# A change to a kernel

A Trainium2 kernel in raw Bass. Each change is traced through the code before it is run; then its result is given, and at the end why.

## The inputs

From the reference program:

~~~python
D_MODEL = 1024
BATCH = 1
SEQ = 1024
DEPTH = 1
DN_HEADS = 8
DN_HEAD_DIM = 64
DN_WIDTH = DN_HEADS * DN_HEAD_DIM
DN_CONV = 3
DN_CHUNK = 64
ATT_GROUPS = ((128, 1), (512, 4), (2048, 16))
N_GROUPS = 3
ATT_HEADS_PER_GROUP = 8
ATT_HEAD_DIM = 64
ATT_HEADS = N_GROUPS * ATT_HEADS_PER_GROUP
ATT_WIDTH = ATT_HEADS * ATT_HEAD_DIM
ATT_OUT_WIDTH = ATT_HEADS_PER_GROUP * ATT_HEAD_DIM
ATT_BLOCK = 64
ALIBI_MAX = 8.0
D_FF = 2816
FFN_CONV = 3
IN_PROJ_SIZES = (3 * DN_WIDTH, DN_WIDTH, 2 * DN_HEADS, 2 * DN_HEADS,
                 ATT_WIDTH, ATT_WIDTH, ATT_WIDTH, D_MODEL, D_MODEL)
D_IN_PROJ = 3 * DN_WIDTH + DN_WIDTH + 4 * DN_HEADS + 3 * ATT_WIDTH + 2 * D_MODEL
EPS = 1e-6
NEG_INF = -1e30
PLE_DIM = 256
NORM_EPS = 1e-6
S5_WIDTH = 512
S5_GROUP = 16
S5_GROUPS = S5_WIDTH // S5_GROUP
S5_STATE = 64
S5_DT_MIN = 1e-3
S5_DT_MAX = 1e-1
LRU_WIDTH = 1280
LRU_HEADS = 10
LRU_HEAD_DIM = LRU_WIDTH // LRU_HEADS
LRU_C = 8.0
CONV_WIDTH = 4
_drawn_inputs = setup_inputs
def setup_inputs(seed=0):
    out = dict(first_inputs(seed))
    for name, value in second_inputs(seed + 1).items():
        if name != "x":
            out[name + "_2"] = value
    return out
def setup_inputs(seed=0):
    import zlib
    import numpy as np
    out = dict(_drawn_inputs(seed))
    spreads = {}
    factors = {'attn_q_norm_w': 8.0,
     'attn_k_norm_w': 8.0,
     's5_a_re_2': 200.0,
     'lru_b_a_2': 50.268,
     'lru_b_x_2': 30.011,
     's5_a_im_2': 36.632,
     's5_log_dt_2': 39.192,
     's5_b_re_2': 49.44,
     's5_b_im_2': 50.256,
     's5_c_re_2': 50.496,
     's5_c_im_2': 49.784}
    for name, (base, spread) in spreads.items():
        noise = np.random.default_rng([zlib.crc32(name.encode()), seed]).standard_normal(out[name].shape)
        drawn = base * np.exp(spread * noise) if base else spread * noise
        out[name] = __import__('jax').numpy.asarray(drawn.astype(out[name].dtype))
    for name, factor in factors.items():
        out[name] = (out[name] * factor).astype(out[name].dtype)
    return out
~~~

## The kernel

This version passes the check below. Parts that the changes do not touch are left out, as marked.

~~~python
from contextlib import ExitStack
import numpy as np
import concourse.bass as bass
from concourse import mybir
F32 = mybir.dt.float32
F32R = mybir.dt.float32r
ALU = mybir.AluOpType
ACT = mybir.ActivationFunctionType
AXX = mybir.AxisListType.X
ds = bass.ds
P = 128
T = 1024
H = T // 2
D = 1024
KD = D // P
# ... lines 16 to 18 left out
NG = 3
# ... lines 20 to 126 left out
def program(nc, a, out):
    with ExitStack() as ctx:
# ... lines 129 to 136 left out
        def at(name, kb, shape, dt=F32):
            assert kb * KB + int(np.prod(shape[1:])) * 4 <= 207 * KB, name
            return nc.alloc_sbuf_tensor_at(name, shape, dt, offset=base + int(kb * KB))
# ... lines 140 to 142 left out
        MX = at("MX", 96, [P, KD, T])
# ... lines 144 to 155 left out
        IDENT, ONES, BLK = con("ident"), con("ones"), con("blk")
        DP = [ctx.enter_context(nc.psum_tensor(f"DP{i}", [P, T], F32)) for i in range(2)]
        B45 = ctx.enter_context(nc.psum_tensor("B45", [P, T], F32))
        B67 = ctx.enter_context(nc.psum_tensor("B67", [P, T], F32))
# ... lines 160 to 171 left out
        def load(sp, b, src, row=None):
# ... lines 173 to 268 left out
        SQ = [at(f"SQ{i}", S0 + 4 * i, [P, T]) for i in range(2)]
# ... lines 270 to 300 left out
        def norm_turn(pe, c):
            pe.wait_ge(rs_ready, c.root + 3)
            for t in range(KD):
                tr = pe.transpose(B45[:, P * t:P * t + P], SQ[0][:, P * t:P * t + P], IDENT)
            tr.then_inc(rs_sum, 1)
# ... lines 306 to 348 left out
        VR, ASQ = at("VR", S0 + 8, [P, T]), at("ASQ", S0 + 12, [P, T])
        VZ = at("VZ", S0 + 16, [P, 10, 2, P])
        SS = [at(f"SS{i}", S0 + 26 + 2 * i, [P, 2, 256]) for i in range(2)]
        PP = [at(f"PP{i}", S0 + 30 + 2 * i, [P, 2, 256]) for i in range(2)]
# ... lines 353 to 359 left out
        BANK = [x[:, i * H:i * H + H] for x in (DP[0], DP[1], B45, B67) for i in range(2)]
        SPS, PTP, PVP, SUMS = BANK[4:6], BANK[6], BANK[7][:, 0:P], BANK[7][:, 256:256 + 4 * NT]
# ... lines 362 to 409 left out
        BANKS = [DP[0], DP[1], B45, B67]
        PAIRS = [B45, B67]
        def attn_pe(pe):
# ... lines 413 to 422 left out
            def turn(i, t):
# ... lines 424 to 428 left out
                for h in range(2):
                    for c, (_, o) in enumerate(chunks):
                        d = P * (h * len(chunks) + c)
                        tr = pe.transpose(PTP[:, d:d + P], PP[t % 2][:, h, o:o + P], IDENT)
                tr.then_inc(pt_ready, 1)
# ... lines 434 to 449 left out
            def turn_v(i):
                pe.wait_ge(vr_ready, i + 1)
                for j in range(NT):
                    tr = pe.transpose(DP[att_block(i, 2).slot][:, P * j:P * j + P], value_view(i % NG, j), IDENT)
                tr.then_inc(vt_ready, 1)
# ... lines 455 to 464 left out
            def spread_k(i):
                pe.wait_ge(rkb_ready, i + 1)
                pe.wait_ge(kraw_ready, i + 1)
                for c in range(NT):
                    tr = pe.transpose(DP[att_block(i, 1).slot][:, P * c:P * c + P], ASQ[:, P * c:P * c + P], IDENT)
                tr.then_inc(spread_ready, 1)
# ... lines 471 to 496 left out
            def stats(n):
# ... lines 498 to 504 left out
                for t in range(NT):
                    tr = pe.transpose(PAIRS[n % 2][0:8, P * t:P * t + P], stat[:, g, t, :], IDENT)
                tr.then_inc(st_t, 1)
# ... lines 508 to 772 left out
        def pool_sums(pool, p):
            for g in (1, 2):
                pool.wait_ge(wb_used, NG * p + g + 1)
                if g == 2:
                    pool.wait_ge(og_sum, 2 * p + 1)
                pool.tensor_tensor(OG[0][:, p, :], OG[0][:, p, :], OG[g][:, p, :], ALU.add).then_inc(og_sum, 1)
        SG = [at(f"SG{i}", S0 + 4 * i, [P, T]) for i in range(2)]
        sg_ready, sg_used, mx_done = sem("sg_ready"), sem("sg_used"), sem("mx_done")
        def mix_pe(pe, name):
            with pe.Fori(0, 8) as m:
                product(pe, Block(name, m, 0), XH, XL)
                product(pe, Block(name, m, 1), YH, YL)
        def mix_act(act, name, done):
            with act.Fori(0, 8) as m:
                b = Block(name, m, 0)
                act.wait_ge(mm_done, b.n + 1)
                act.wait_ge(sg_used, m + done)
                act.activation(SG[0][:, :], DP[b.slot][:, :], ACT.Sigmoid).then_inc(sg_ready, 1)
                act.wait_ge(sg_ready, m + (done + 1))
                act.sem_inc(psum_free[b.slot], 1)
        def mix_dve(dve, name, done, add, first):
            with dve.Fori(0, 8) as m:
                b = Block(name, m, 1)
                dve.wait_ge(mm_done, b.n + 1)
                dve.wait_ge(sg_ready, m + (done + 1))
                o = MX[:, ds(m, 1), :].rearrange("p a n -> p (a n)")
                if add:
                    dve.tensor_tensor(SG[1][:, :], SG[0][:, :], DP[b.slot][:, :], ALU.mult).then_inc(sg_used, 1)
                    dve.wait_ge(sg_used, m + (done + 1))
                    dve.tensor_tensor(o, o, SG[1][:, :], ALU.add).then_inc(mx_done, 1)
                else:
                    dve.tensor_tensor(o, SG[0][:, :], DP[b.slot][:, :], ALU.mult).then_inc(sg_used, 1)
                    dve.wait_ge(sg_used, m + (done + 1))
                    dve.sem_inc(mx_done, 1)
                dve.wait_ge(mx_done, m + (done + 1))
                dve.sem_inc(psum_free[b.slot], 1)
        KQ = at("KQ", 64, [P, 2, T])
        OA = at("OA", 80, [P, NPAIR, T])
        DQ = [[at(f"DQ{v}{e}", 96 + 8 * v + 4 * e, [P, 2, 2, 2, P]) for e in range(2)] for v in range(2)]
        AA = [[at(f"AA{v}{e}", 112 + 4 * v + 2 * e, [P, 2, 2, P]) for e in range(2)] for v in range(2)]
        XX = [[at(f"XX{v}{e}", 120 + 4 * v + 2 * e, [P, 2, 2, P]) for e in range(2)] for v in range(2)]
        YY = [[at(f"YY{v}{e}", S0 + 38 + 4 * v + 2 * e, [P, 2, 2, P]) for e in range(2)] for v in range(2)]
        CM, SB = at("CM", S0, [P, 6, 2, 64]), at("SB", S0 + 3, [P, 2, P])
        CUM, ABN = at("CUM", S0 + 4, [P, 5, 2, NT, 8]), at("ABN", S0 + 6.5, [P, NT, 48])
        RB = [at(f"RB{e}", S0 + 8 + 2 * e, [P, 2, 2, P]) for e in range(2)]
        PM = [at(f"PM{e}", S0 + 12 + e, [P, 2, 2, 64]) for e in range(2)]
        TMP, V1, V2, OQ = (at(n, S0 + 14 + i, [P, 2, 2, 64]) for i, n in enumerate(("TMP", "V1", "V2", "OQ")))
        KN = at("KN", S0 + 18, [P, NT, P])
        VB = at("VB", S0 + 22, [P, 2, NT, P])
        OD, OSQ = at("OD", S0 + 30, [P, NT, P]), at("OSQ", S0 + 34, [P, NT, P])
        PSC = at("PSC", S0 + 46, [P, 3, 2, NT, 2])
        RK = [at(f"RK{i}", S0 + 46.375 + 0.125 * i, [P, 2, NT, 2]) for i in range(2)]
        EGT = at("EGT", S0 + 46.625, [P, 2 * NT, NPAIR])
        SS16 = at("SS16", S0 + 46.875, [P, 2 * NT])
        VT, CVT = at("VT", 116, [P, T]), at("CVT", 124, [P, T])
        DSQ = at("DSQ", S0 + 38, [P, T])
        mx_dram = nc.dram_tensor("mx_dram", [P, KD, T], F32, kind="Internal").ap()
        AB = at("AB", 96, [48, T])
        AB1, AB2 = at("AB1", 100, [16, T]), at("AB2", 104, [16, T])
        NEA = at("NEA", 108, [16, 1])
        PT_X, PT_U, PT_E = BANK[0:2], BANK[2:4], BANK[4:6]
        PT_V, PT_S = BANK[6], BANK[7]
        cm_in, mx_out = once("cm_in"), once("mx_out")
        mx_in = [once(f"mx_in{i}") for i in range(4)]
        ab_set, ab_act, ab_dve, abt, abn_ready, cum_ps, cum_act, cum_dve = (once(n) for n in (
            "ab_set", "ab_act", "ab_dve", "abt", "abn_ready", "cum_ps", "cum_act", "cum_dve"))
        cv_mid, cv_dve, cv_silu, dsq_ready, ss_ready, rt_ready, rk_ready, z_ready = (once(n) for n in (
            "cv_mid", "cv_dve", "cv_silu", "dsq_ready", "ss_ready", "rt_ready", "rk_ready", "z_ready"))
        k_turned, kn_ready, v_turned, vb_ready, st_zero = (once(n) for n in (
            "k_turned", "kn_ready", "v_turned", "vb_ready", "st_zero"))
        rb_ready, r_ready, ex_ready, e_ready, g_ready, dec_ready, a_turned, aa_ready, x0_part, x0_ready, x_turned, \
            y0_ready = (once(n) for n in ("rb_ready", "r_ready", "ex_ready", "e_ready", "g_ready", "dec_ready",
                                          "a_turned", "aa_ready", "x0_part", "x0_ready", "x_turned", "y0_ready"))
        lp_ready, lpm_ready, lxt_ready, lx_ready, lu_ready, ly_ready = ([once(f"{n}{e}") for e in range(2)] for n in (
            "lp_ready", "lpm_ready", "lxt_ready", "lx_ready", "lu_ready", "ly_ready"))
        ks_ready, qs_ready, tmp_ready, oq_ready, v_ps, v1_ready, v2_ready, ds_ready, qkv_ready, st_ready, oqs_ready, \
            o_done = (once(n) for n in ("ks_ready", "qs_ready", "tmp_ready", "oq_ready", "v_ps", "v1_ready", "v2_ready",
                                        "ds_ready", "qkv_ready", "st_ready", "oqs_ready", "o_done"))
        o_sq, o_red, o_w, o_root, o_scale, o_norm, o_turned, oa_done = (once(n) for n in (
            "o_sq", "o_red", "o_w", "o_root", "o_scale", "o_norm", "o_turned", "oa_done"))
        NL = 6
        NGRP = NPAIR * NT
        def grp(n):
            return n // NT, n % NT, n % 2, n // 2 % 2
        def chunk(s, d):
            return 7 - s if d else s
        def toks(s, d):
            return slice(P * chunk(s, d), P * chunk(s, d) + P)
        def updates(n):
            return n // NT * 7 + n % NT
        def twice(v):
            return v.rearrange("p (a k) -> p a k", a=1).broadcast_to([P, 2, P])
        def part(x, l, t):
            return x.rearrange("p (m t b) -> p t m b", t=2, b=2 << l)[:, t]
        def halves(y, l):
            b = 2 << l
            whole = y[:, :, :, :]
            row = whole.ap[0]
            return bass.AP(whole.tensor, whole.offset + b, ap=[[row[0], row[1]], [2 * P - b, 2], [2 * b, P // b], [1, b]])
        def turn_of(n, d):
            return n // 2 * 4 + 2 * d + n % 2 + 1
        def half(i):
            return slice(64 * i, 64 * i + 64)
        def beta(p):
            return ABN[:, :, 32:48].rearrange("p c (d h) -> p d c h", d=2)[:, :, :, 2 * p:2 * p + 2]
        def mx_spill(sp, m):
            sp.wait_ge(gb_done, m + 1)
            sp.dma_start(mx_dram[:, m, :], GB[m][:, :]).then_inc(mx_out, 16)
        def mx_fill(sp):
            sp.wait_ge(mx_out, 128)
            sp.wait_ge(qkv_ready, NGRP - 2)
            sp.dma_start(MX[:, 0:2, :], mx_dram[:, 0:2, :]).then_inc(mx_in[0], 16)
            for e in range(2):
                sp.wait_ge(lu_ready[e], 16 * NL)
            sp.dma_start(MX[:, 4:6, :], mx_dram[:, 4:6, :]).then_inc(mx_in[2], 16)
            sp.dma_start(MX[:, 6:8, :], mx_dram[:, 6:8, :]).then_inc(mx_in[3], 16)
            sp.wait_ge(qkv_ready, NGRP)
            sp.dma_start(MX[:, 2:4, :], mx_dram[:, 2:4, :]).then_inc(mx_in[1], 16)
        def out_block(m):
            return Block("attnout", m // 2, m % 2)
        def attnout_pe(pe):
            def ab_turn(k):
                if k == 2:
                    pe.wait_ge(ab_act, 5)
                    pe.wait_ge(ab_dve, 2)
                    for c in range(NT):
                        tr = pe.transpose(B45[:, 48 * c:48 * c + 48], AB[:, P * c:P * c + P], IDENT[0:48, 0:48])
                    tr.then_inc(abt, 1)
            def cum_sums(k):
                if k == 2:
                    pe.wait_ge(abn_ready, 1)
                    for kind in range(2):
                        for d in range(2):
                            o = H + (2 * kind + d) * 64
                            mm = pe.matmul(B45[:, o:o + 64].rearrange("p (c h) -> p c h", h=8),
                                           con("ones") if kind else con("tri", d, P), ABN[:, :, 8 * d:8 * d + 8],
                                           start=True, stop=True)
                    mm.then_inc(cum_ps, 1)
            for m in range(8):
                product(pe, out_block(m), YHB, YL, None if m else lambda k: ((yh_ready, k + 1), (yl_ready, k + 1)),
                        within={3: ab_turn, 5: cum_sums}.get(m))
        def attnout_act(act):
            act.wait_ge(abt, 1)
            act.activation(ABN[:, :, :].rearrange("p c n -> p (c n)"), B45[:, 0:48 * NT], ACT.Copy).then_inc(
                abn_ready, 1)
            act.wait_ge(cum_ps, 1)
            act.activation(CUM[:, 0].rearrange("p d c h -> p (d c h)"), B45[:, H:H + P], ACT.Copy).then_inc(cum_act, 1)
            act.activation(CUM[:, 3].rearrange("p d c h -> p (d c h)"), B45[:, H + P:H + 256], ACT.Exp).then_inc(
                cum_act, 1)
            act.activation(CUM[:, 4].rearrange("p d c h -> p (d c h)"), B45[:, H:H + P], ACT.Exp).then_inc(cum_act, 1)
            act.wait_ge(cum_dve, 1)
            act.activation(CUM[:, 2], CUM[:, 2], ACT.Exp).then_inc(cum_act, 1)
        def attnout_dve(dve):
            dve.wait_ge(og_sum, 2 * NPAIR)
            dve.memset(AB[:, :], 0.0).then_inc(ab_set, 1)
            for m in range(8):
# ... lines 929 to 951 left out
        def delta_pe(pe):
            def scan1(n):
                p, s, e, v = grp(n)
                if s:
                    pe.wait_ge(st_ready, updates(n))
                else:
                    pe.wait_ge(st_zero, p + 1)
                    pe.wait_ge(vb_ready, p + 1)
                for d in range(2):
                    mm = pe.matmul(PT_S[:, P * d:P * d + P], KQ[:, 0, toks(s, d)], SB[:, d, :], start=True, stop=True)
                mm.then_inc(ks_ready, 1)
                if n:
                    pe.wait_ge(o_done, n)
                for d in range(2):
                    mm = pe.matmul(PT_V[:, P * d:P * d + P], KQ[:, 1, toks(s, d)], SB[:, d, :], start=True, stop=True)
                mm.then_inc(qs_ready, 1)
            def scan2(n):
                p, s, e, v = grp(n)
                pe.wait_ge(ly_ready[e], NL * (n // 2 + 1))
                pe.wait_ge(tmp_ready, n + 1)
                pe.wait_ge(oq_ready, n + 1)
                for d in range(2):
                    for h in range(2):
                        o = 256 + P * d + 64 * h
                        mm = pe.matmul(PT_V[:, o:o + 64], YY[v][e][:, d, h, :], TMP[:, d, h, :], start=True, stop=True)
                mm.then_inc(v_ps, 1)
            def scan3(n):
                p, s, e, v = grp(n)
                if s < 7:
                    pe.wait_ge(v2_ready, updates(n) + 1)
                    for d in range(2):
                        mm = pe.matmul(PT_S[:, 256 + P * d:256 + P * d + P], KN[:, chunk(s, d), :],
                                       V2[:, d].rearrange("p h n -> p (h n)"), start=True, stop=True)
                    mm.then_inc(ds_ready, 1)
                pe.wait_ge(v1_ready, n + 1)
                for d in range(2):
                    for h in range(2):
                        o = P * d + 64 * h
                        mm = pe.matmul(PT_V[:, o:o + 64], DQ[v][e][:, d, h, 1, :], V1[:, d, h, :], start=True, stop=True)
                mm.then_inc(qkv_ready, 1)
            def spread_g(n):
                p, s, e, v = grp(n)
                pe.wait_ge(rb_ready, n + 1)
                if n >= 2:
                    pe.wait_ge(y0_ready, n - 1)
                else:
                    pe.wait_ge(cum_dve, 4)
                for d in range(2):
                    mm = pe.matmul(PT_E[e][:, 256 * d:256 * d + 256], ONES, RB[e][:, d].rearrange("p h n -> p (h n)"),
                                   start=True, stop=True)
                mm.then_inc(r_ready, 1)
            def gram(n, d):
                p, s, e, v = grp(n)
                if d == 0:
                    pe.wait_ge(ex_ready, n // 2 * 2 + 2)
                    if s < 2:
                        pe.wait_ge(cv_silu, 3 * p + 2)
                else:
                    pe.wait_ge(dec_ready, turn_of(n + 1, 0))
                for i in range(2):
                    for h in range(2):
                        r = slice(64 * h, 64 * h + 64)
                        mm = pe.matmul(PT_E[h][:, 256 * i:256 * i + 256].rearrange("p (a n) -> p a n", a=2),
                                       KQ[r, 0, toks(s + i, d)], KQ[r, :, toks(s + i, d)], start=True, stop=True)
                mm.then_inc(g_ready, 1)
            def turn_a(n):
                p, s, e, v = grp(n)
                pe.wait_ge(dec_ready, turn_of(n // 2 * 2 + 1, 1))
                for d in range(2):
                    for h in range(2):
                        o = P * (2 * d + h)
                        tr = pe.transpose(PT_E[e][:, o:o + P], DQ[v][e][:, d, h, 0, :], IDENT)
                tr.then_inc(a_turned, 1)
            def turn_x0(n):
                p, s, e, v = grp(n)
                pe.wait_ge(x0_ready, n + 1)
                for d in range(2):
                    for h in range(2):
                        o = P * (2 * d + h)
                        tr = pe.transpose(PT_E[e][:, o:o + P], XX[v][e][:, d, h, :], IDENT)
                tr.then_inc(x_turned, 1)
            def times_a(n, l):
                p, s, e, v = grp(n)
                if l == 0:
                    pe.wait_ge(y0_ready, n + 1)
                if n // 2 * NL + l:
                    pe.wait_ge(ly_ready[e], n // 2 * NL + l)
                for h in range(2):
                    for d in range(2):
                        o = 64 * (2 * d + h)
                        if l == NL - 1:
                            r, c = half(1 - d), half(d)
                            mm = pe.matmul(PT_U[e][c, o:o + 64], AA[v][e][r, d, h, c], YY[v][e][r, d, h, r],
                                           start=True, stop=True)
                        else:
                            mm = pe.matmul(PT_U[e][:, o:o + 64].rearrange("p (m b) -> p m b", b=2 << l),
                                           AA[v][e][:, d, h, :], part(YY[v][e][:, d, h, :], l, 1 - d),
                                           start=True, stop=True)
                mm.then_inc(lp_ready[e], 1)
            def turn_y(n, l):
                p, s, e, v = grp(n)
                if n // 2 * 5 + l > 1:
                    pe.wait_ge(lx_ready[e], n // 2 * 5 + l - 1)
                for d in range(2):
                    for h in range(2):
                        o = P * (2 * d + h)
                        tr = pe.transpose(PT_X[e][:, o:o + P], YY[v][e][:, d, h, :], IDENT)
                tr.then_inc(lxt_ready[e], 1)
            def times_x(n, l):
                p, s, e, v = grp(n)
# ... lines 1062 to 1071 left out
            def turn_o(p):
# ... lines 1073 to 1075 left out
                for c in range(NT):
                    tr = pe.transpose(B67[:, P * c:P * c + P], OD[:, c, :], IDENT)
                tr.then_inc(o_turned, 1)
# ... lines 1079 to 1103 left out
            def scans_last(p):
                b = NT * p - 1
                def hook(k):
# ... lines 1107 to 1110 left out
                    if k == 6:
# ... lines 1112 to 1114 left out
                        for c in range(NT):
                            tr = pe.transpose(B67[:, P * c:P * c + P], KQ[:, 0, P * c:P * c + P], IDENT)
                        tr.then_inc(k_turned, 1)
# ... lines 1118 to 1127 left out
            def during_z(p):
                def hook(k):
                    if p and k == 0:
                        turn_o(p - 1)
                    if k == 2:
                        gram(NT * p, 1)
                    if k == 4:
                        turn_a(NT * p)
                    if k == 5:
                        turn_a(NT * p + 1)
                    if k == 7:
                        pe.wait_ge(cv_silu, 3 * p + 3)
                        if p:
                            pe.wait_ge(oa_done, p)
                        else:
                            pe.wait_ge(rt_ready, 2)
                        for c in range(NT):
                            tr = pe.transpose(B67[:, P * c:P * c + P], VT[:, P * c:P * c + P], IDENT)
                        tr.then_inc(v_turned, 1)
                return hook
            def between(p, m, q):
                if m:
                    a = NT * p + 2 * m - 2
                    if q == 0:
                        scan1(a)
                    if q == 1:
                        scan2(a)
                    if q == 2:
                        scan3(a)
                    if q == 3:
                        scan1(a + 1)
                    if q == 4:
                        scan2(a + 1)
                    if q == 5:
                        scan3(a + 1)
                if m < 3:
                    n = NT * p + 2 * m + 2
                    if q == 0:
# ... lines 1166 to 1176 stand in the diff
                        turn_x0(n)
                    if q == 11:
                        turn_x0(n + 1)
            for p in range(NPAIR):
                if p:
                    for e in range(2):
                        pe.wait_ge(lx_ready[e], 5 * 4 * p)
                product(pe, Block("dn", p, 0), XH, XL, within=scans_first(p))
                if p:
                    for e in range(2):
                        pe.wait_ge(ly_ready[e], NL * 4 * p)
                product(pe, Block("dn", p, 1), XH, XL, within=scans_last(p))
                product(pe, Block("dn", p, 2), XH, XL, within=during_v(p))
                product(pe, Block("dn", p, 3), XH, XL, within=during_z(p))
                turn_x0(NT * p)
                turn_x0(NT * p + 1)
                freed(pe, Block("dn", p, 2))
                freed(pe, Block("dn", p, 3))
                pe.wait_ge(cm_in, 16)
                for m in range(4):
                    a = NT * p + 2 * m
                    for l in range(NL):
                        times_a(a, l)
                        times_a(a + 1, l)
                        if l:
                            turn_y(a, l)
                            turn_y(a + 1, l)
                        between(p, m, 2 * l)
                        times_x(a, l)
                        times_x(a + 1, l)
                        between(p, m, 2 * l + 1)
            for e in range(2):
                pe.wait_ge(lx_ready[e], 5 * 16)
                pe.wait_ge(ly_ready[e], NL * 16)
# ... lines 1211 to 1232 left out
        def delta_act(act):
            def scale_qs(n):
                p, s, e, v = grp(n)
                act.wait_ge(qs_ready, n + 1)
                for d in range(2):
                    for h in range(2):
                        o, i = P * d + 64 * h, 2 * p + h
                        cp = act.activation(OQ[:, d, h, :], PT_V[:, o:o + 64], ACT.Copy,
                                            scale=CUM[:, 4, d, chunk(s, d), i:i + 1])
                cp.then_inc(oq_ready, 1)
            def values(n):
                p, s, e, v = grp(n)
                act.wait_ge(v_ps, n + 1)
                if s < 7:
                    for d in range(2):
                        for h in range(2):
                            o = 256 + P * d + 64 * h
                            cp = act.activation(V2[:, d, h, :], PT_V[:, o:o + 64], ACT.Copy,
                                                scale=PSC[:, 2, d, chunk(s, d), h:h + 1])
                    cp.then_inc(v2_ready, 1)
                act.activation(V1[:, :, :, :].rearrange("p d h n -> p (d h n)"), PT_V[:, 256:512], ACT.Copy).then_inc(
# ... lines 1254 to 1258 left out
            def take_a(n):
                p, s, e, v = grp(n)
                act.wait_ge(a_turned, n + 1)
                for d in range(2):
                    for h in range(2):
                        o = P * (2 * d + h)
                        cp = act.activation(AA[v][e][:, d, h, :], PT_E[e][:, o:o + P], ACT.Copy,
                                            scale=PSC[:, 0, d, chunk(s, d), h:h + 1])
                cp.then_inc(aa_ready, 1)
            def take_y0(n):
                p, s, e, v = grp(n)
                act.wait_ge(x_turned, n + 1)
                act.activation(YY[v][e][:, :, :, :].rearrange("p d h n -> p (d h n)"), PT_E[e], ACT.Copy).then_inc(
# ... lines 1272 to 1282 left out
                if p == 0 and pos == 0:
                    act.wait_ge(mx_out, 128)
                o = COLS["dnconv"] + 12 + 4 * i + p
                act.activation(CVT[:, :], DP[b.slot][:, :], ACT.Copy, scale=COL[:, o:o + 1]).then_inc(cv_mid, 1)
            def conv_silu(p, pos):
                act.wait_ge(cv_dve, 6 * p + 2 * pos + 2)
                dst = (KQ[:, 0, :], KQ[:, 1, :], VT[:, :])[pos]
                act.activation(dst, CVT[:, :], ACT.Silu).then_inc(cv_silu, 1)
                if pos < 2:
                    act.wait_ge(cv_silu, 3 * p + pos + 1)
                    if 2 * p + pos:
                        act.wait_ge(ss_ready, 2 * p + pos)
                    act.activation(DSQ[:, :], dst, ACT.Square).then_inc(dsq_ready, 1)
            def root(p, i):
                act.wait_ge(ss_ready, 2 * p + i + 1)
                act.activation(RK[p % 2][:, i].rearrange("p c h -> p (c h)"), PT_S[:, 16 * i:16 * i + 16], ACT.Sqrt,
                               bias=EPS).then_inc(rt_ready, 1)
            def o_square(p):
                act.wait_ge(o_done, NT * p + NT)
                act.activation(OSQ[:, :, :], OD[:, :, :], ACT.Square).then_inc(o_sq, 1)
            def o_roots(p):
                act.wait_ge(o_w, 2 * p + 2)
                act.activation(SS16[:, :], SS16[:, :], ACT.Sqrt, bias=EPS).then_inc(o_root, 1)
            def between(p, m, q):
                if m:
                    a = NT * p + 2 * m - 2
                    if q == 0:
                        scale_qs(a)
                    if q == 1:
                        values(a)
                    if q == 3:
                        scale_qs(a + 1)
                    if q == 4:
                        values(a + 1)
                if m < 3:
# ... lines 1318 to 1326 stand in the diff
                        take_y0(n)
                    if q == 11:
                        take_y0(n + 1)
            for p in range(NPAIR):
                a, b = NT * p - 2, NT * p - 1
                if p:
                    scale_qs(a)
                exponential(NT * p)
                if p:
                    values(a)
                exponential(NT * p + 1)
                if p:
                    scale_qs(b)
                conv_mid(p, 0)
                if p:
                    values(b)
                conv_silu(p, 0)
                if p:
                    o_square(p - 1)
                act.wait_ge(k_turned, p + 1)
                act.activation(KN[:, :, :].rearrange("p c n -> p (c n)"), B67[:, :], ACT.Copy).then_inc(kn_ready, 1)
                conv_mid(p, 1)
                root(p, 0)
                if p:
                    o_roots(p - 1)
                conv_silu(p, 1)
                conv_mid(p, 2)
                root(p, 1)
                conv_silu(p, 2)
                take_a(NT * p)
                take_a(NT * p + 1)
                z = Block("dn", p, 3)
                act.wait_ge(mm_done, z.n + 1)
                act.activation(OA[:, p, :], DP[z.slot][:, :], ACT.Silu).then_inc(z_ready, 1)
                act.wait_ge(z_ready, p + 1)
                act.sem_inc(psum_free[z.slot], 1)
                take_y0(NT * p)
                take_y0(NT * p + 1)
                for m in range(4):
                    a = NT * p + 2 * m
                    for l in range(NL):
                        if l:
                            take_x(a, l)
                            take_x(a + 1, l)
                        between(p, m, 2 * l)
                        between(p, m, 2 * l + 1)
            for n in (NGRP - 2, NGRP - 1):
                scale_qs(n)
                values(n)
            o_square(NPAIR - 1)
            o_roots(NPAIR - 1)
        def delta_dve(dve):
            def exponents(n):
                p, s, e, v = grp(n)
                dve.wait_ge(r_ready, n + 1)
                for d in range(2):
                    for h in range(2):
                        o, i = 256 * d + P * h, 2 * p + h
                        x = dve.scalar_tensor_tensor(out=RB[e][:, d, h, :], in0=PT_E[e][:, o:o + P],
                                                     scalar=CUM[:, 0, d, chunk(s, d), i:i + 1], in1=con("mneg", d, P),
                                                     op0=ALU.subtract, op1=ALU.add)
                x.then_inc(ex_ready, 1)
            def decayed(n, d):
                p, s, e, v = grp(n)
                dve.wait_ge(g_ready, n // 2 * 2 + d + 1)
                dve.wait_ge(e_ready, n + 1)
                for h in range(2):
                    x = dve.scalar_tensor_tensor(out=DQ[v][e][:, d, h], in0=PT_E[h][:, 256 * e:256 * e + 256].rearrange(
                                                     "p (a n) -> p a n", a=2),
                                                 scalar=RK[p % 2][:, 0, chunk(s, d), h:h + 1],
                                                 in1=twice(RB[e][:, d, h, :]), op0=ALU.mult, op1=ALU.mult)
                x.then_inc(dec_ready, 1)
            def residual(n):
                p, s, e, v = grp(n)
                dve.wait_ge(ks_ready, n + 1)
                for d in range(2):
                    for h in range(2):
                        o, c = P * d + 64 * h, chunk(s, d)
                        x = dve.scalar_tensor_tensor(out=TMP[:, d, h, :], in0=PT_S[:, o:o + 64],
                                                     scalar=PSC[:, 1, d, c, h:h + 1],
                                                     in1=VB[:, d, c, 64 * h:64 * h + 64], op0=ALU.mult, op1=ALU.add)
                x.then_inc(tmp_ready, 1)
            def update(n):
                p, s, e, v = grp(n)
                dve.wait_ge(ds_ready, updates(n) + 1)
                for d in range(2):
                    for h in range(2):
                        r, o = slice(64 * h, 64 * h + 64), 256 + P * d + 64 * h
                        x = SB[r, d, 64 * h:64 * h + 64]
                        c = NT * d + chunk(s, d)
                        x = dve.scalar_tensor_tensor(out=x, in0=x, scalar=EGT[r, c, p:p + 1], in1=PT_S[r, o:o + 64],
                                                     op0=ALU.mult, op1=ALU.add)
                x.then_inc(st_ready, 1)
            def outputs(n):
                p, s, e, v = grp(n)
                dve.wait_ge(qkv_ready, n + 1)
                if s < 4:
                    dve.wait_ge(oq_ready, n + 1)
                else:
                    dve.wait_ge(oqs_ready, 4 * p + s - 3)
                for d in range(2):
                    x = dve.tensor_tensor(OD[:, chunk(s, d), :], PT_V[:, P * d:P * d + P],
                                          OQ[:, d].rearrange("p h n -> p (h n)"), ALU.add)
                x.then_inc(o_done, 1)
            def masked(n, l):
# ... lines 1432 to 1471 left out
                dve.wait_ge(o_root, p + 1)
                dve.reciprocal(SS16[:, :], SS16[:, :]).then_inc(o_scale, 1)
                dve.wait_ge(o_scale, 2 * p + 1)
                rq = RK[p % 2][:, 1].rearrange("p c h -> p (c h)")
                dve.scalar_tensor_tensor(out=SS16[:, :], in0=SS16[:, :], scalar=0.125, in1=rq, op0=ALU.mult,
                                         op1=ALU.mult).then_inc(o_scale, 1)
                dve.wait_ge(o_scale, 2 * p + 2)
                o = OD[:, :, :].rearrange("p c (h n) -> p (c h) n", h=2)
                dve.tensor_tensor(o, o, SS16[:, :].rearrange("p (a k) -> p a k", k=1).broadcast_to([P, 2 * NT, 64]),
                                  ALU.mult).then_inc(o_norm, 1)
            def o_out(p):
                dve.wait_ge(o_turned, p + 1)
                dve.wait_ge(z_ready, p + 1)
                dve.scalar_tensor_tensor(out=OA[:, p, :], in0=B67[:, :], scalar=col("dnw"), in1=OA[:, p, :],
                                         op0=ALU.mult, op1=ALU.mult).then_inc(oa_done, 1)
            def inverse_root(p, i):
                dve.wait_ge(rt_ready, 2 * p + i + 1)
                r = RK[p % 2][:, i].rearrange("p c h -> p (c h)")
                dve.reciprocal(r, r).then_inc(rk_ready, 1)
                dve.wait_ge(rk_ready, 2 * p + i + 1)
            def between(p, m, q):
                if m:
                    a = NT * p + 2 * m - 2
                    if q == 0:
                        residual(a)
                    if q == 2:
                        update(a)
                        outputs(a)
                    if q == 3:
                        residual(a + 1)
                    if q == 5:
                        update(a + 1)
                        outputs(a + 1)
                if m < 3:
# ... lines 1506 to 1520 stand in the diff
                if p:
                    residual(a)
                exponents(NT * p)
                if p:
                    update(a)
                    outputs(a)
                exponents(NT * p + 1)
                if p:
                    residual(b)
                taps(p, 0)
                if p:
                    outputs(b)
                    dve.wait_ge(qs_ready, NT * p)
                dve.memset(SB[:, :, :], 0.0).then_inc(st_zero, 1)
                if p:
                    o_sums(p - 1)
                taps(p, 1)
                inverse_root(p, 0)
                rk = RK[p % 2][:, 0].rearrange("p (d c) h -> p d c h", d=1).broadcast_to([P, 2, NT, 2])
                dve.tensor_tensor(PSC[:, 0], beta(p), rk, ALU.mult)
                for i in (1, 2):
                    dve.tensor_tensor(PSC[:, i], CUM[:, i, :, :, 2 * p:2 * p + 2], rk, ALU.mult)
                if p:
                    o_scaled(p - 1)
                decayed(NT * p, 0)
                decayed(NT * p + 1, 0)
                if p:
                    o_out(p - 1)
                taps(p, 2)
                inverse_root(p, 1)
                decayed(NT * p, 1)
                decayed(NT * p + 1, 1)
                dve.wait_ge(v_turned, p + 1)
                for d in range(2):
# ... lines 1555 to 1579 left out
        def delta_pool(pool):
# ... lines 1581 to 1589 left out
            def first_level(n):
# ... lines 1591 to 1596 left out
                for d in range(2):
                    x = pool.tensor_tensor(XX[v][e][:, d], twice(IDENT), XX[v][e][:, d], ALU.subtract)
# ... lines 1599 to 1805 left out
        XB = at("XB", 28.5, [P, 2, NP5, 8, 16])
# ... lines 1807 to 1822 left out
        HALF = [x[:, i * H:i * H + H] for x in BANKS for i in range(2)]
# ... lines 1824 to 1859 left out
        def prep_pe(pe):
            pe.wait_ge(pr_xb, 1)
            pe.wait_ge(rs_sqrt, 1)
            for n in range(8):
                for i in range(4):
                    t = 4 * (n % 4) + i
                    tr = pe.transpose(HALF[n][:, P * i:P * i + P], XB[:, n // 4, t].rearrange("p j c -> p (j c)"),
                                      IDENT)
                tr.then_inc(pr_w1t, 1)
# ... lines 1869 to 1978 left out
        with nc.Block() as block:
# ... lines 1980 to 2036 left out
            def _(pool):
# ... lines 2038 to 2048 left out
                mx_split(None, pool, 0, MX, None)
# ... lines 2050 to 2055 left out
            def _(act):
# ... lines 2057 to 2066 left out
                mx_split(act, None, 0, MX, last_block("mixa"))
# ... lines 2068 to 2070 left out
            def _(dve):
# ... lines 2072 to 2079 left out
                for i in range(4):
                    dve.wait_ge(mx_in[i], 16)
                mix_dve(dve, "mixa", 0, True, False)
                dve.wait_ge(x_in, 32)
                mx_lo(dve, 1, 0, MX)
# ... lines 2085 to 2161 left out
        def s5_pe(pe):
            def turn_x5(n):
# ... lines 2164 to 2166 left out
                for j in range(8):
                    tr = pe.transpose((B45, B67)[n % 2][:, P * j:P * j + P],
                                      XT5[n % 2][:, :].rearrange("p (s j) -> p j s", j=8)[:, j, :], IDENT)
                tr.then_inc(x5_turned, 1)
# ... lines 2171 to 2178 left out
            for n in range(8):
                for i in range(4):
                    tr = pe.transpose(HALF[n][:, P * i:P * i + P], X5[:, 4 * n + i].rearrange("p j c -> p (j c)"),
                                      IDENT)
                tr.then_inc(ut, 1)
# ... lines 2184 to 2212 left out
            for b in range(4):
                pe.wait_ge(ge_ready, b + 1)
                for j in range(8):
                    tr = pe.transpose(BANKS[b][:, P * j:P * j + P], U5[:, 8 * b + j, :], IDENT)
                tr.then_inc(yt, 1)
# ... lines 2218 to 2637 left out
        def end_act(act):
# ... lines 2639 to 2649 left out
            mx_split(act, None, KD, MX, last_block("gatel"))
# ... lines 2651 to 2672 left out
            for k in range(KD):
                act.wait_ge(x3_ready, k + 1)
                act.activation(XH[:, k, :], MX[:, k, :], ACT.Copy).then_inc(xh_ready, 1)
# ... lines 2676 to 2695 left out
        def end_dve(dve):
            with dve.Fori(0, 4) as m:
                for i in range(2):
# ... lines 2699 to 2701 left out
                    mx = MX[:, ds(n, 1), :].rearrange("p a n -> p (a n)")
# ... lines 2703 to 2705 left out
            mx_lo(dve, 1, KD, MX)
# ... lines 2707 to 2711 left out
            for k in range(KD):
# ... lines 2713 to 2717 left out
                dve.tensor_tensor(MX[:, k, :], MX[:, k, :], B67[:, :], ALU.add).then_inc(x3_ready, 1)
            for m in range(KD):
# ... lines 2720 to 2729 left out
                dve.tensor_tensor(MX[:, m, :], MX[:, m, :], SG[1][:, :], ALU.add).then_inc(out_ready, 1)
        def end_pool(pool):
# ... lines 2732 to 2735 left out
            mx_split(None, pool, KD, MX, None)
# ... lines 2737 to 2741 left out
            for k in range(KD):
                pool.wait_ge(xh_ready, c4.nt + k + 1)
                pool.tensor_tensor(XL[:, k, :], MX[:, k, :], XH[:, k, :].bitcast(F32), ALU.subtract).then_inc(
# ... lines 2745 to 2747 left out
        with nc.Block() as block:
            @block.sync
            def _(sp):
# ... lines 2751 to 2774 left out
                sp.dma_start(MX[:, :, :], x2_dram).then_inc(x3_in, 16)
# ... lines 2776 to 2780 left out
                for m in range(KD):
                    sp.wait_ge(out_ready, m + 1)
                    sp.dma_start(out[:, m, :], MX[:, m, :]).then_inc(out_done, 16)
# ... lines 2784 to 2884 left out
def kernel(**inputs):
# ... lines 2886 to 2892 left out
    a = {k[3:]: nc.dram_tensor(k, list(v.shape), _mybir.dt.from_np(v.dtype), kind="ExternalInput").ap()
# ... lines 2894 to 2899 left out
~~~

## The check

Each version is built for the chip and then run in the instruction-level simulator with its race detector on. The run must end, and the outputs must be finite and agree with the reference within bounds. A version can fail by a data race, a semaphore race, a deadlock, NaN or inf, wrong values, a read of memory that it has not written, or a refusal by the build. The simulator fills memory that was never written with NaN and refuses most reads of bytes that still belong to an earlier tile.

## Change 1, to the kernel above

~~~diff
--- before.py
+++ after.py
@@ -1166,11 +1166,11 @@
                         spread_g(n)
                     if q == 1:
                         spread_g(n + 1)
-                    if q == 4:
+                    if q == 3:
                         gram(n, 0)
-                    if q == 6:
+                    if q == 5:
                         gram(n, 1)
-                    if q == 8:
+                    if q == 7:
                         turn_a(n)
                         turn_a(n + 1)
                     if q == 10:
@@ -1318,9 +1318,9 @@
                     n = NT * p + 2 * m + 2
                     if q == 2:
                         exponential(n)
-                    if q == 4:
+                    if q == 3:
                         exponential(n + 1)
-                    if q == 8:
+                    if q == 7:
                         take_a(n)
                         take_a(n + 1)
                     if q == 10:
@@ -1506,15 +1506,13 @@
                     n = NT * p + 2 * m + 2
                     if q == 1:
                         exponents(n)
-                    if q == 3:
+                    if q == 2:
                         exponents(n + 1)
                     if q == 4:
                         decayed(n, 0)
-                    if q == 5:
                         decayed(n + 1, 0)
                     if q == 6:
                         decayed(n, 1)
-                    if q == 7:
                         decayed(n + 1, 1)
             for p in range(NPAIR):
                 a, b = NT * p - 2, NT * p - 1
~~~

### Trace

1. The diff, hunk by hunk.
 - PE `between`: `gram(n,0)` moves from q4 to q3, `gram(n,1)` from q6 to q5, and both `turn_a` calls from q8 to q7. These touch PT_E[0], PT_E[1], g_ready and a_turned.
 - ACT `between`: `exponential(n+1)` moves from q4 to q3 and both `take_a` from q8 to q7. These touch RB, AA, e_ready and aa_ready.
 - DVE `between`: `exponents(n+1)` moves from q3 to q2, `decayed(n+1,0)` from q5 to q4, and `decayed(n+1,1)` from q7 to q6. These touch RB, DQ, ex_ready and dec_ready.

2. Can the moved waits form a cycle? On PE at q3, `scan1(a+1)` comes first, then `gram(n,0)` waits `ex_ready >= n//2*2+2`. For n=4 that is 6, given by DVE `exponents(5)` at q2. That call needs r_ready 6 from PE q1. DVE q2 also holds `outputs(a)`, fed by `scan3(a)` at PE q2. All of these stand earlier on PE, so this closes.

3. Next, `gram(n,1)` at PE q5 waits `dec_ready >= turn_of(n+1,0)`; for n=4 that is 5//2*4+0+1+1 = 10. The first four blocks give 8, and `decayed(4,0)` and `decayed(5,0)` at DVE q4 give 9 and 10. They need g_ready 5 (PE q3) and e_ready 6 (ACT q3). ACT q3 runs `scale_qs(a+1)`, which needs qs_ready from PE q3, before the gram. No cycle appears. `turn_a` at q7 wants turn_of(5,1)=12, given at DVE q6 after g_ready 6 from PE q5. The left-out `masked` and the DVE level loop are not judged here.

4. Is PT_E safe? `gram(n,0)` overwrites both E banks after ex_ready shows both `exponents` calls have read them. `gram(n,1)` overwrites after both d=0 `decayed` calls, and `turn_a` after all four. The banks pass from reader to writer through semaphores.

5. Who still reads DQ when `decayed` writes it? The write is `out=DQ[v][e][:, d, h]`, both the a=0 and a=1 halves. The index comes from `return n // NT, n % NT, n % 2, n // 2 % 2`. In `between(p,m,q)` the scan block is a = NT*p+2m-2 and the prepared block is n = NT*p+2m+2 = a+4. For p=0, m=1: a=0, n=4. grp(0) gives v=0, e=0 and grp(4) gives v=0, e=0. grp(1) and grp(5) both give v=0, e=1. The buffers are shared.

6. The reader is `scan3`: `pe.matmul(PT_V[:, o:o + 64], DQ[v][e][:, d, h, 1, :], V1[:, d, h, :]`. `scan3(0)` is at PE q2 and `scan3(1)` at PE q5, neither moved. For e=0, DVE q2 `outputs(0)` waits `qkv_ready >= 1`, so `decayed(4,0)` at q4 follows the read. That pair closes.

7. For e=1, the read by `scan3(1)` signals qkv_ready 2, and DVE awaits it in `outputs(1)` at q5. Before the change `decayed(5,0)` stood at q5, after `outputs(1)` in the same call. Now it stands at q4, ahead of that wait. Does another wait cover it? Its own waits are g_ready 5, from `gram(4,0)` at PE q3, before `scan3(1)`; and e_ready 6, from ACT q3, before `values(1)` at ACT q4. `residual(1)` at DVE q3 waits ks_ready 2, from PE q3. A level-2 product that `masked` could await comes from PE `times_a` of l=2, also before PE q5. None implies `scan3(1)` is done.

8. In the other direction, `scan3(1)` waits v2_ready 2 and v1_ready 2. Both come from ACT `values(1)`, after v_ps 2 from `scan2(1)`, which waits tmp_ready 2 (DVE q3) and oq_ready 2. None needs `decayed(5,0)`. So DQ[0][1][:, 0, h, 1, :] is written by DVE and read by PE with no order either way. The Trainium skill (the architecture page) says engines run in parallel and synchronize only through semaphores.

9. The same occurs at m=2: a+1=3, n+1=7, both v=1, e=1, and for each p. At m=0 there is no scan in `between`, and at m=3 no preparation. `decayed(n+1,1)` at q6 follows `outputs(a+1)` at q5, so d=1 is safe.

10. Weighing: the unordered DQ[v][1] d=0 write against `scan3(a+1)` is in the program on every schedule, first at p=0, m=1. Finite wrong values may follow too, since block 5's matrix can stand in for block 1's, but the race detector should meet the unordered pair first. No deadlock was found. The forecast is a data race.

Verdict before the run: it fails with a data race (chance of passing: 4 in 100).

### Result

The version failed with a data race.

~~~text
RaceCondition: Single-core race (core 0)
READ(DQ01_118) without proper synchronization with prior op WRITE(DQ01_118) which is DVE instruction #848, but this READ is only synchronized with DVE instructions through #845.
Prior Instruction I-5788 : DVE TensorScalarPtr wait:S[e_ready]>=6 out=[dt.float32@DQ01_118_set:[[1024, 128], [1, 256]]] in=[dt.float32@B45_set+256:[[1024, 128], [1, 256]], dt.float32@RK0_150_set+10:[[32, 128], [1, 1]], dt.float32@RB1_138_set:[[512, 128], [0, 2], [1, 128]]] op0=AluOpType.mult reverse0=False op1=AluOpType.mult reverse1=False apply_transpose=False is_tensor_scalar_addr=False is_scalar_tensor_tensor=True is_tensor_tensor_scan=False negate_second_output=False 
Current Instruction I-12939 :  PE Matmult wait:S[v1_ready]>=2 out=[dt.float32@B67_set:[[1024, 128], [1, 64]]] in=[dt.float32@V1_142_set:[[256, 128], [1, 64]], dt.float32@DQ01_118_set+128:[[1024, 128], [1, 128]]] start_tensor_calc=True stop_tensor_calc=True tile_size=(128, 128) tile_position=(0, 0) 
~~~

## Trying a fix

Step 7 found this fault. I-5788 is `decayed(5, 0)` (`e_ready` >= 6) writing DQ01. I-12939 is `scan3(1)` (`v1_ready` >= 2) reading it. The write at q4 has to stand behind `outputs(1)` at q5; `decayed(n, 0)` can stay at q4, as step 6 shows.

~~~diff
--- before.py
+++ after.py
@@ -1511,4 +1511,5 @@
                     if q == 4:
                         decayed(n, 0)
+                    if q == 5:
                         decayed(n + 1, 0)
                     if q == 6:
~~~

At q5 DVE passes `outputs(a + 1)`, which waits for `scan3(a + 1)`, before it overwrites that matrix. The new risk is `gram(n, 1)`, kept at PE q5, which now waits for a DVE product of the same q. `scan3(a + 1)` and the level-2 products stand ahead of it on PE, so no cycle appears, provided the left-out DVE loop likely needs no level-3 product before q5. The order of `dec_ready` counts is unchanged. Chance of passing: 87 in 100.

The patched version passed the check.

The run confirms that the write behind `outputs(a + 1)` is ordered and that `gram(n, 1)` at PE q5 closes no cycle, a point that the forecast left to a guess at left-out lines; it was not run on a chip. The patch cures the fault and gives up one moved call, `decayed(n + 1, 0)` at q4. A direct `qkv_ready` wait before the write at q4 would also order the pair, but it is untested. It would hold DVE until `scan3(a + 1)` at PE q5. The level-2 `times_x` calls stand ahead of that point on PE, and the left-out lines decide whether they need a DVE product that comes after q4, in which case the wait would deadlock.

## Why change 1 failed

A reused buffer may be written only once its last reader on another engine is known to be done. That rule comes from the architecture page: engines are parallel and ordered only by semaphores. Before the change the `qkv_ready` wait inside `outputs(a + 1)` supplied it, as a side effect of standing ahead of `decayed(n + 1, 0)` at q5.

A chip would be exposed too: the PE read may find block 5's matrix. Wrong values on a chip: not run.

The trace in hindsight. The forecast was right. Steps 5, 7 and 8 decided it, and the message confirms their pair. Step 7's remark on `masked` rested on left-out lines; the message settles it for this pair. The failing run did not settle the absence of a deadlock in steps 2 and 3. The patched version ran to its end, which settles it for that version, with `decayed(n + 1, 0)` at q5, and not for the placement at q4.

To carry over. When a write into a reused buffer is moved earlier on its engine, find the wait that stood before it and covered the slot's last reader on another engine, and check whether the move passes that wait, even if the wait belongs to another function.
